# Deferring the last four per-layer-embedding tiles into the start of the gate/up product stream of the FFN

A Trainium2 kernel in Tile, reviewed for correctness before it was run.

## The reference

~~~python
import math
import jax, jax.numpy as jnp
from jax import lax
import numpy as np
D_MODEL = 1024
BATCH = 1
SEQ = 1024
DEPTH = 1
HEAD_DIM = 64
RET_HEADS = 8
ATTN_HEADS = 8
ATTN_KV_HEADS = 2
ATTN_GROUP = ATTN_HEADS // ATTN_KV_HEADS
RET_WIDTH = RET_HEADS * HEAD_DIM
ATTN_WIDTH = ATTN_HEADS * HEAD_DIM
KV_WIDTH = ATTN_KV_HEADS * HEAD_DIM
MIX_WIDTH = RET_WIDTH + ATTN_WIDTH
IN_PROJ_WIDTH = 4 * RET_WIDTH + ATTN_WIDTH + 2 * KV_WIDTH
CHUNK = 128
WINDOW = 128
BLOCK = 128
PLE_DIM = 256
FFN_HIDDEN = ((8 * D_MODEL + 767) // 768) * 256
ALPHA = (2.0 * DEPTH) ** 0.25
BETA = (8.0 * DEPTH) ** -0.25
LN_EPS = 1e-5
GN_EPS = 1e-5
NEG_INF = -1e30
kernel_name = "hybrid_retention_swa_deepnorm_encoder"
def _layer_norm(x, gain, bias):
    xf = x.astype(jnp.float32)
    mu = jnp.mean(xf, axis=-1, keepdims=True)
    var = jnp.mean(jnp.square(xf - mu), axis=-1, keepdims=True)
    return (xf - mu) * lax.rsqrt(var + LN_EPS) * gain.astype(jnp.float32) + bias.astype(jnp.float32)
def _retention_one_direction(q, k, v, log_gamma):
    b, h, s, d = q.shape
    n = s // CHUNK
    q = q.reshape(b, h, n, CHUNK, d)
    k = k.reshape(b, h, n, CHUNK, d)
    v = v.reshape(b, h, n, CHUNK, d)
    idx = jnp.arange(CHUNK, dtype=jnp.float32)
    diff = idx[:, None] - idx[None, :]
    lg = log_gamma[:, None, None]
    decay_in = jnp.where(diff >= 0, jnp.exp(lg * jnp.maximum(diff, 0.0)), 0.0)
    k_decay = jnp.exp(log_gamma[:, None] * (CHUNK - 1.0 - idx)[None, :])
    q_decay = jnp.exp(log_gamma[:, None] * (idx + 1.0)[None, :])
    chunk_decay = jnp.exp(log_gamma * CHUNK)
    scores = jnp.einsum('bhncd,bhnsd->bhncs', q, k) * decay_in[None, :, None]
    y_inner = jnp.einsum('bhncs,bhnse->bhnce', scores, v)
    kv = jnp.einsum('bhnsd,bhnse->bhnde', k * k_decay[None, :, None, :, None], v)
    def step(state, kv_n):
        return state * chunk_decay[None, :, None, None] + kv_n, state
    _, r_prev = lax.scan(step, jnp.zeros((b, h, d, d), q.dtype), jnp.moveaxis(kv, 2, 0))
    r_prev = jnp.moveaxis(r_prev, 0, 2)
    y_cross = jnp.einsum('bhncd,bhnde->bhnce', q * q_decay[None, :, None, :, None], r_prev)
    return (y_inner + y_cross).reshape(b, h, s, d)
def _bidirectional_retention(q, k, v, log_gamma_fwd, log_gamma_bwd, gn_gain, gate):
    b, s, _ = q.shape
    to_heads = lambda t: jnp.transpose(t.astype(jnp.float32).reshape(b, s, RET_HEADS, HEAD_DIM), (0, 2, 1, 3))
    qh, kh, vh = to_heads(q), to_heads(k) * (HEAD_DIM ** -0.5), to_heads(v)
    y_f = _retention_one_direction(qh, kh, vh, log_gamma_fwd)
    flip = lambda t: jnp.flip(t, axis=2)
    y_b = flip(_retention_one_direction(flip(qh), flip(kh), flip(vh), log_gamma_bwd))
    y = y_f + y_b
    mu = jnp.mean(y, axis=-1, keepdims=True)
    var = jnp.mean(jnp.square(y - mu), axis=-1, keepdims=True)
    y = (y - mu) * lax.rsqrt(var + GN_EPS)
    y = jnp.transpose(y, (0, 2, 1, 3)).reshape(b, s, RET_WIDTH) * gn_gain.astype(jnp.float32)
    return y * jax.nn.silu(gate.astype(jnp.float32))
def _alibi_slopes(n_heads):
    return 2.0 ** (-8.0 * (jnp.arange(n_heads, dtype=jnp.float32) + 1.0) / n_heads)
def _windowed_gqa(q, k, v, sink):
    b, s, _ = q.shape
    n = s // BLOCK
    qb = q.astype(jnp.float32).reshape(b, n, BLOCK, ATTN_KV_HEADS, ATTN_GROUP, HEAD_DIM)
    def neighbour_blocks(t):
        tp = jnp.pad(t.astype(jnp.float32).reshape(b, s, ATTN_KV_HEADS, HEAD_DIM),
                     ((0, 0), (BLOCK, BLOCK), (0, 0), (0, 0)))
        tp = tp.reshape(b, n + 2, BLOCK, ATTN_KV_HEADS, HEAD_DIM)
        return jnp.concatenate([tp[:, :-2], tp[:, 1:-1], tp[:, 2:]], axis=2)
    kb, vb = neighbour_blocks(k), neighbour_blocks(v)
    scores = jnp.einsum('bnqhgd,bnshd->bnhgqs', qb, kb) * (HEAD_DIM ** -0.5)
    qi = jnp.arange(BLOCK)
    kj = jnp.arange(3 * BLOCK)
    dist = jnp.abs(kj[None, :] - BLOCK - qi[:, None])
    key_pos = jnp.arange(n)[:, None] * BLOCK - BLOCK + kj[None, :]
    valid = (dist <= WINDOW)[None] & ((key_pos >= 0) & (key_pos < s))[:, None, :]
    slopes = _alibi_slopes(ATTN_HEADS).reshape(ATTN_KV_HEADS, ATTN_GROUP)
    alibi = -slopes[:, :, None, None] * dist.astype(jnp.float32)[None, None]
    scores = jnp.where(valid[None, :, None, None], scores + alibi[None, None], NEG_INF)
    sink_l = sink.astype(jnp.float32).reshape(ATTN_KV_HEADS, ATTN_GROUP)[None, None, :, :, None, None]
    m = jnp.maximum(jnp.max(scores, axis=-1, keepdims=True), sink_l)
    e = jnp.exp(scores - m)
    denom = jnp.sum(e, axis=-1, keepdims=True) + jnp.exp(sink_l - m)
    probs = e / denom
    out = jnp.einsum('bnhgqs,bnshd->bnqhgd', probs, vb)
    return out.reshape(b, s, ATTN_WIDTH)
def setup_inputs(seed: int = 0) -> dict:
    key = jax.random.key(seed)
    ks = jax.random.split(key, 18)
    nrm = lambda k, shape, scale: jax.random.normal(k, shape, jnp.float32) * scale
    base_log2 = -5.0 - jnp.arange(RET_HEADS, dtype=jnp.float32)
    return {
        "x": nrm(ks[0], (BATCH, SEQ, D_MODEL), 1.0),
        "p": nrm(ks[1], (DEPTH, BATCH, SEQ, PLE_DIM), 1.0),
        "w_in": nrm(ks[2], (DEPTH, D_MODEL, IN_PROJ_WIDTH), D_MODEL ** -0.5),
        "ret_decay_fwd": base_log2[None] + nrm(ks[3], (DEPTH, RET_HEADS), 0.1),
        "ret_decay_bwd": base_log2[None] + nrm(ks[4], (DEPTH, RET_HEADS), 0.1),
        "ret_gn_gain": 1.0 + nrm(ks[5], (DEPTH, RET_WIDTH), 0.02),
        "attn_sink": nrm(ks[6], (DEPTH, ATTN_HEADS), 0.5),
        "w_out": nrm(ks[7], (DEPTH, MIX_WIDTH, D_MODEL), BETA * MIX_WIDTH ** -0.5),
        "ln1_gain": 1.0 + nrm(ks[8], (DEPTH, D_MODEL), 0.02),
        "ln1_bias": nrm(ks[9], (DEPTH, D_MODEL), 0.02),
        "w_ffn_gate": nrm(ks[10], (DEPTH, D_MODEL, FFN_HIDDEN), D_MODEL ** -0.5),
        "w_ffn_up": nrm(ks[11], (DEPTH, D_MODEL, FFN_HIDDEN), D_MODEL ** -0.5),
        "w_ffn_down": nrm(ks[12], (DEPTH, FFN_HIDDEN, D_MODEL), BETA * FFN_HIDDEN ** -0.5),
        "w_ple_proj": nrm(ks[13], (DEPTH, PLE_DIM, D_MODEL), BETA * PLE_DIM ** -0.5),
        "w_ple_gate": nrm(ks[14], (DEPTH, D_MODEL, D_MODEL), D_MODEL ** -0.5),
        "ln2_gain": 1.0 + nrm(ks[15], (DEPTH, D_MODEL), 0.02),
        "ln2_bias": nrm(ks[16], (DEPTH, D_MODEL), 0.02),
    }
def reference(x, p, w_in, ret_decay_fwd, ret_decay_bwd, ret_gn_gain, attn_sink, w_out,
              ln1_gain, ln1_bias, w_ffn_gate, w_ffn_up, w_ffn_down, w_ple_proj, w_ple_gate,
              ln2_gain, ln2_bias):
    split_points = [RET_WIDTH, 2 * RET_WIDTH, 3 * RET_WIDTH, 4 * RET_WIDTH,
                    4 * RET_WIDTH + ATTN_WIDTH, 4 * RET_WIDTH + ATTN_WIDTH + KV_WIDTH]
    h = x.astype(jnp.float32)
    for i in range(DEPTH):
        u = jnp.einsum('bsd,de->bse', h, w_in[i].astype(jnp.float32))
        rq, rk, rv, rg, aq, ak, av = jnp.split(u, split_points, axis=-1)
        lg_f = jnp.log1p(-jnp.exp2(ret_decay_fwd[i].astype(jnp.float32)))
        lg_b = jnp.log1p(-jnp.exp2(ret_decay_bwd[i].astype(jnp.float32)))
        y_ret = _bidirectional_retention(rq, rk, rv, lg_f, lg_b, ret_gn_gain[i], rg)
        y_att = _windowed_gqa(aq, ak, av, attn_sink[i])
        mix = jnp.einsum('bse,ed->bsd', jnp.concatenate([y_ret, y_att], axis=-1),
                         w_out[i].astype(jnp.float32))
        h = _layer_norm(ALPHA * h + mix, ln1_gain[i], ln1_bias[i])
        g = jnp.einsum('bsd,df->bsf', h, w_ffn_gate[i].astype(jnp.float32))
        up = jnp.einsum('bsd,df->bsf', h, w_ffn_up[i].astype(jnp.float32))
        ffn = jnp.einsum('bsf,fd->bsd', jax.nn.silu(g) * up, w_ffn_down[i].astype(jnp.float32))
        ple = jnp.einsum('bsr,rd->bsd', p[i].astype(jnp.float32), w_ple_proj[i].astype(jnp.float32))
        ple_gate = jax.nn.sigmoid(jnp.einsum('bsd,de->bse', h, w_ple_gate[i].astype(jnp.float32)))
        h = _layer_norm(ALPHA * h + ffn + ple_gate * ple, ln2_gain[i], ln2_bias[i])
    return h.astype(x.dtype)
_drawn_inputs = setup_inputs
def setup_inputs(seed=0):
    import zlib
    import numpy as np
    out = dict(_drawn_inputs(seed))
    spreads = {}
    factors = {'ret_gn_gain': 8.0,
     'attn_sink': 8.0,
     'ln1_gain': 2.96,
     'ln1_bias': 2.809,
     'ln2_gain': 2.864,
     'ln2_bias': 2.858}
    for name, (base, spread) in spreads.items():
        noise = np.random.default_rng([zlib.crc32(name.encode()), seed]).standard_normal(out[name].shape)
        drawn = base * np.exp(spread * noise) if base else spread * noise
        out[name] = __import__('jax').numpy.asarray(drawn.astype(out[name].dtype))
    for name, factor in factors.items():
        out[name] = (out[name] * factor).astype(out[name].dtype)
    return out
~~~

## The kernel before

This version passed the check below.

Parts that the change does not touch are left out, as marked.

~~~python
import concourse.bass as bass
import concourse.tile as tile
from concourse import mybir
F32 = mybir.dt.float32
F32R = mybir.dt.float32r
AF = mybir.ActivationFunctionType
ALU = mybir.AluOpType
AX = mybir.AxisListType
PSUM = bass.MemoryType.PSUM
P = 128
S = 1024
D = 1024
KT = D // P
NT = S // P
HF = 512
NPAIR = 4
HID = 2816
NHID = HID // P
ALPHA = 2.0 ** 0.25
EPS = 1e-5
NKT = 3 * P
WARM = 7
NSC = 4
C_ID, C_DP, C_DN = 0, 128, 256
C_QF, C_QB, C_BASE = 384, 512, 640
C_KF, C_KB, C_MH, C_TWO, C_BD = 1024, 1025, 1026, 1027, 1028
C_W = 1030
C_MF, C_MB = 1030, 1158
def layer(tc, xT, xn, w_first, w_mt, w_rv, w_out, w_pg, w_pe, pT, w_gu, w_dn,
# ... lines 30 to 35 left out
    cp = ent(tc.tile_pool(name="cp", bufs=1))
    ps = ent(tc.tile_pool(name="ps", bufs=2, space=PSUM))
    dr = ent(tc.tile_pool(name="dr", bufs=1, space=bass.MemoryType.DRAM))
    zd = dr.tile([NT, P, D], F32, name="zd")
    ad = dr.tile([NHID // 2, 4, P, 2, HF], F32, name="ad")
    ws = [dr.tile([2, P, D], F32, name=f"ws{k}") for k in range(4)]
    cstack = ent(contextlib.ExitStack())
    big = cstack.enter_context(tc.tile_pool(name="big", bufs=1))
    wp = cstack.enter_context(tc.tile_pool(name="wp", bufs=4))
# ... lines 45 to 48 left out
    def bank(tag, shape=(P, HF)):
        return ps.tile(list(shape), F32, tag=tag, bufs=NB[tag], name=nm("b" + tag))
    NB = {"mm": 2, "s": 2, "t": 2, "o": 2}
    ring = [t for k in range(4) for t in NB if k < NB[t]]
    rot = [0]
    def anybank(shape=(P, HF)):
        rot[0] += 1
        return bank(ring[rot[0] % 8], shape)
    def split(raw, hi, lo):
        act.activation(hi, raw, AF.Copy)
# ... lines 59 to 64 left out
    def cmm(key, *args, **kw):
        ins = pe.matmul(*args, **kw)
        if key in last:
            tc.add_manual_dep(ins.ins, last[key], mybir.DependencyInfo(
                mybir.DependencyClass.NoSync, mybir.DependencyReason.DATA), reason="accumulation order")
        last[key] = ins.ins.name
    def rawt(w):
        return wp.tile([P, w], F32, tag="raw", bufs=2, name=nm("raw"))
    def unit(src, pl=None, tag="w", cut=1):
        r = rawt(HF)
        sp.dma_start(r, src)
        t = (pl or wp).tile([P, 2, HF], F32R, tag=tag, bufs=4, name=nm("w"))
        split(r, t[:, 0, :], t[:, 1, :])
        return t
    def unit2(src, pl=None, tag="w"):
# ... lines 80 to 82 left out
        for i in range(2):
            t = (pl or wp).tile([P, 2, HF], F32R, tag=tag, bufs=4, name=nm("w"))
# ... lines 85 to 87 left out
    def big16(shape=(P, 2, 2, S)):
        return big.tile(list(shape), F32R, tag="H", bufs=4, name=nm("H"))
    bp = cstack.enter_context(contextlib.ExitStack())
    bpool = bp.enter_context(tc.tile_pool(name="bp", bufs=1))
    def bt(shape, tag, bufs=None, dt=F32):
        return bpool.tile(list(shape), dt, tag=tag, bufs=bufs, name=nm(tag))
    zero = bt([P, HF], "sq", 1, mybir.dt.bfloat16)
    pool.memset(zero, 0.0)
    zb = bank("o")
    for _ in range(WARM):
        pe.matmul(zb, zero[:, :P], zero, start=True, stop=True)
    xr4 = bt([P, 4, S], "rv")
    xraw = [xr4[:, k, :] for k in range(4)] + [bt([P, S], t) for t in ("pt", "qq", "av")] + [bt([P, S], "rkq", 3)]
    xs = []
    st = {}
    for (m, h), t in zip([(m, h) for m in range(4) for h in range(2)], [t for t in ("mm", "s", "t", "o") for _ in range(NB[t])]):
        st[m, h] = bank(t)
    wf = []
    with tc.manual_schedule(engines={mybir.EngineType.DVE, mybir.EngineType.SP}):
        for kt in range(KT):
# ... lines 108 to 111 left out
            if kt == 0:
# ... lines 113 to 118 left out
                def first_w(j):
                    wt_ = wp.tile([P, 2, HF], F32R, tag="w", bufs=4, name=nm("w"))
# ... lines 121 to 140 left out
    cst = cp.tile([P, C_W], F32, name="cst")
    sp.dma_start(cst, consts[:, 0:C_W])
    masks = cp.tile([P, 2, P], mybir.dt.bfloat16, name="masks")
# ... lines 144 to 147 left out
    skb = cp.tile([P, 8], F32, name="skb")
    sp.dma_start(skb, sink.partition_broadcast(P))
    gn = cp.tile([P, 4], F32, name="gn")
    sp.dma_start(gn, gng)
    rr = cp.tile([P, 24], F32, name="rr")
# ... lines 153 to 155 left out
    lt = cp.tile([P, 4, 24], F32, name="lt")
# ... lines 157 to 166 left out
    lg = cp.tile([P, 24], F32, name="lg")
    dve.scalar_tensor_tensor(lg, rr, -1.0, t_, ALU.mult, ALU.mult)
    kd = cp.tile([P, 2, 8], F32, name="kd")
    act.activation(kd[:, 0, :], lg[:, 0:8], AF.Exp, scale=cst[:, C_KF:C_KF + 1])
    act.activation(kd[:, 1, :], lg[:, 8:16], AF.Exp, scale=cst[:, C_KB:C_KB + 1])
    cd = cp.tile([P, 8], F32, name="cd")
# ... lines 173 to 213 left out
    def mtile(idx, evac):
# ... lines 215 to 217 left out
        def step(h, kt):
            if kt == 0:
                hold["b"] = bank("mm")
            b, w = hold["b"], hold["w"][kt // 4]
            c = slice((kt % 4) * P, (kt % 4 + 1) * P)
# ... lines 223 to 227 left out
    def enqueue(tiles):
# ... lines 229 to 231 left out
        for f in tiles[0][0]:
            f()
        for n, (_, steps) in enumerate(tiles):
            if n + 1 < len(tiles):
                for k, f in enumerate(tiles[n + 1][0]):
                    steps[2 * k] = lambda f=f, g=steps[2 * k]: both(f, g)
            queue.extend(steps)
# ... lines 239 to 244 left out
    def av_turn(h):
        tb = bank("t", (P, 4, P))
        for j in range(4):
            pe.transpose(tb[:, j, :], avt[h][:, j * P:(j + 1) * P], ident)
        act.activation(av[:, 4 * h:4 * h + 4, :], tb, AF.Copy)
    rv = bt([P, NT, HF], "rv")
    def proj_rv():
        wr = []
        def load(kt):
            r = rawt(HF)
            sp.dma_start(r, w_rv[kt])
            t = big.tile([P, 2, HF], F32R, tag="A", bufs=8, name=nm("A")) if kt < 6 else \
                bt([P, 2, HF], ("pt", "qq")[kt - 6], dt=F32R)
            split(r, t[:, 0, :], t[:, 1, :])
            wr.append(t)
        hold = {}
        def step(t, kt):
            if kt == 0:
                hold["b"] = bank("mm")
            b = hold["b"]
            c = slice(t * P, (t + 1) * P)
# ... lines 266 to 273 left out
    class Retention:
        def __init__(self, i, y):
            self.i, self.y = i, y
            self.rk, self.rq, _ = pairs[i]
            self.A = [bt([P, NT - 1, P], f"kv{d}") for d in range(2)]
            self.kdec, self.pt, self.qq, self.ym = {}, {}, {}, {}
            self.qd = bt([P, 2, P], "qd")
            for d, c in ((0, C_QF), (1, C_QB)):
# ... lines 282 to 289 left out
        def keys(self, q):
            i = self.i
            tb = bank("t", (P, 2, P))
            for j in range(2):
                n = 2 * q + j
# ... lines 295 to 302 left out
        def kv(self, q):
            b = bank("t", (P, 2, 2, P))
            js = [[j for j in range(2) if 2 * q + j != (7, 0)[d]] for d in range(2)]
            for d in range(2):
# ... lines 307 to 323 left out
        def scores(self, hh):
            pt = self.pt[hh] = bt([P, 2, 4, P], "pt")
            bb = [bank("s", (P, 4, P)) for _ in range(2)]
            for j in range(4):
                c = slice((4 * hh + j) * P, (4 * hh + j + 1) * P)
# ... lines 329 to 331 left out
            for h in range(2):
                dve.tensor_tensor(pt[:, h], bb[h], self.dt[:, h, :].unsqueeze(1).to_broadcast([P, 4, P]), ALU.mult)
            qq = self.qq[hh] = bt([P, 2, 4, P], "qq")
            for d in range(2):
                dve.tensor_tensor(qq[:, d], self.rq[:, hh * HF:(hh + 1) * HF].rearrange("p (n c) -> p n c", n=4),
                                  self.qd[:, d, :].unsqueeze(1).to_broadcast([P, 4, P]), ALU.mult)
        def out(self, hh, js):
            i = self.i
            if js[0] == 0:
                self.o = bank("o", (P, 4, P))
            o, pt, qq = self.o, self.pt[hh], self.qq[hh]
            for j in js:
                n = 4 * hh + j
                cr = [(qq[:, d, j, :], self.A[d][:, (n - 1, n)[d], :]) for d in range(2) if n != (0, 7)[d]]
                def inner(h, start, stop):
                    e = slice(64 * h, 64 * h + 64)
                    pe.matmul(o[:, j, e], pt[:, h, j, :], rv[:, n, i * P + 64 * h:i * P + 64 * h + 64],
                              start=start, stop=stop)
                if len(cr) == 2:
# ... lines 351 to 373 left out
        def turn(self, hh):
            ymf = self.ym[hh].rearrange("p (n h) e -> p n (h e)", h=2)
            tb = bank("t", (P, 4, P))
            for j in range(4):
                pe.transpose(tb[:, j, :], ymf[:, j, :], ident)
# ... lines 379 to 382 left out
    class Attention:
        def __init__(self, i, y):
            self.i, self.y, self.qs = i, y, pairs[i][2]
            self.st, self.sc, self.pt, self.o = {}, {}, {}, {}
        def scores(self, n):
            i, qs = self.i, self.qs
# ... lines 389 to 399 left out
            for g in range(2):
                b = bank("s")
                pe.matmul(b[:, :nk], qs[g][:, qc], k1[g][:, lo * P:hi * P], start=True, stop=False)
                pe.matmul(b[:, :nk], qs[g][:, qc], kz[g][:, lo * P:hi * P], start=False, stop=True)
# ... lines 404 to 412 left out
        def turn(self, n):
            lo, hi = span(n)
            self.pt[n] = []
            for g in range(2):
                tb = bank("t", (P, 4, P))
                for kb in range(hi - lo):
                    pe.transpose(tb[:, kb, :], self.sc[n][g][:, kb * P:(kb + 1) * P], ident)
                p_ = bt([P, 3, P], "ptr", 4)
                act.activation(p_[:, :hi - lo, :], tb[:, :hi - lo, :], AF.Copy)
                self.pt[n].append(p_)
        def values(self, n):
            hh, j = divmod(n, 4)
            lo, hi = span(n)
            if j == 0:
                self.o[hh] = bank("o", (P, 4, P))
            for kb in range(hi - lo):
                for g in range(2):
                    pe.matmul(self.o[hh][64 * g:64 * g + 64, j, :], av[:, lo + kb, 64 * g:64 * g + 64],
                              self.pt[n][g][:, kb, :], start=kb == 0, stop=kb == hi - lo - 1)
            if j == 3:
                act.activation(self.half(hh), self.o[hh], AF.Copy)
# ... lines 434 to 436 left out
    def ytile(k):
        ys[k] = big.tile([P, S], F32, tag="A", bufs=8, name=nm("y"))
# ... lines 439 to 480 left out
    F = None
    with tc.manual_schedule(engines={mybir.EngineType.PE}):
# ... lines 483 to 490 left out
        K, C, N = (lambda q: (r.keys, q)), (lambda q: (r.kv, q)), (lambda q: (r.norm, q))
        Q, X = (lambda q: (r.scores, q)), (lambda q: (r.turn, q))
        Y = lambda hh, k: (r.out, hh, (2 * k, 2 * k + 1))
# ... lines 494 to 508 left out
    cpool = cstack.enter_context(tc.tile_pool(name="cpool", bufs=1, reuse_waits="tile"))
    def ct(shape, tag, bufs=None, dt=F32):
        return cpool.tile(list(shape), dt, tag=tag, bufs=bufs, name=nm(tag))
    order = [0, 1, 2, 3, 4, 5, 7, 6]
    yT = []
    for n, k in enumerate(order):
        if n % 2 == 0:
            yp = big16()
# ... lines 517 to 551 left out
    HB = {}
    def hslot(i, j):
        HB[i, j] = ct([P, 2, 4, HF], ("h2", "h3", "h0a", "h0b")[2 * j + i], dt=F32R)
    def to_hT(t):
        tt = slice((t % 4) * P, (t % 4 + 1) * P)
        for q in range(2):
            hh = HB[q, t // 4]
            tb = bank("to"[q], (P, 4, P))
            for j in range(4):
                k = 4 * q + j
# ... lines 562 to 581 left out
    def new_acc():
        accs.append(big.tile([P, D], F32, tag="A", bufs=8, name=nm("acc")))
        stts.append(ct([P, 16], "stt", 8))
    bs = {(t, h): bank(ring[2 * t + h]) for t in range(4) for h in range(2)}
    for kt in range(KT):
        for t in range(4):
# ... lines 588 to 597 left out
    for t in range(4, NT):
        new_acc()
        bb = [bank(k) for k in ("mm", "s")]
        for kt in range(KT):
            for h in range(2):
# ... lines 603 to 622 left out
            ts += unit2(src[q], *((wp, "w") if k % 2 == 0 else (cpool, "u")))
        return ts
    def mm3c(o, lh, ll, rh, rl, start, stop):
        pe.matmul(o, lh, rh, start=start, stop=False, skip_group_check=True)
        pe.matmul(o, lh, rl, start=False, stop=False, skip_group_check=True)
        pe.matmul(o, ll, rh, start=False, stop=stop, skip_group_check=True)
    TT = {}
    hi = lambda i, j, c: HB[i, j][:, 0, c, :].bitcast(F32)
    lo = lambda i, j, c: HB[i, j][:, 1, c, :].bitcast(F32)
    qs_ = [slice(2 * q, 2 * q + 2) for q in range(2)]
    def atile():
        return big.tile([P, 2, HF], F32, tag="A", bufs=8, name=nm("f"))
    def put(n, x, c):
        split(x, TT[n][:, 0, c, :], TT[n][:, 1, c, :])
    xs3 = [atile() for _ in range(2)]
    def t3():
        TT[3] = big16((P, 2, 4, HF))
        for q, e in enumerate((dve, pool)):
            x, c = xs3[q], qs_[q]
            e.tensor_tensor(x, hi(0, 0, c), hi(1, 0, c), ALU.subtract)
            e.tensor_tensor(x, x, lo(0, 0, c), ALU.add)
            e.tensor_tensor(x, x, lo(1, 0, c), ALU.subtract)
        for q in range(2):
            put(3, xs3[q], qs_[q])
    def less(x, i, j, c, y):
        dve.tensor_tensor(x, hi(i, j, c), y, ALU.subtract)
        dve.tensor_tensor(x, x, lo(i, j, c), ALU.add)
    def t2(q):
        if q == 0:
            TT[2] = big16((P, 2, 4, HF))
        less(xs3[q], 0, 1, qs_[q], xs3[q])
        put(2, xs3[q], qs_[q])
    xs1 = []
    def t1(q):
        if q == 0:
            TT[1] = big16((P, 2, 4, HF))
        xs1.append(ct([P, 2, HF], "ln", 2))
        less(xs1[q], 1, 0, qs_[q], xs3[q])
        put(1, xs1[q], qs_[q])
    def t4(q):
        if q == 0:
            TT[4] = ct([P, 2, 4, HF], "h2", dt=F32R)
        less(xs3[q], 1, 1, qs_[q], xs3[q])
        put(4, xs3[q], qs_[q])
    MS, TO = ("mm", "mm", "s", "s"), ("t", "t", "o", "o")
    LEFT = {1: lambda: HB[0, 1], 2: lambda: HB[1, 1], 3: lambda: HB[1, 0], 4: lambda: TT[4], 5: lambda: TT[1],
            6: lambda: TT[2], 7: lambda: TT[3]}
    nprod = [0]
    def prod(p, bs, start, stop, side=()):
        w, L = pg(p, nprod[0]), LEFT[p]()
        nprod[0] += 1
        for kt in range(4):
            for k in range(4):
                c = slice(k * P, (k + 1) * P)
                mm3c(bs[k], L[:, 0, kt, c], L[:, 1, kt, c], w[kt][:, 0, :], w[kt][:, 1, :],
                     start and kt == 0, stop and kt == 3)
            if kt < len(side):
                side[kt]()
    def banks(tags):
        return [bank(t) for t in tags]
    def quad():
        ts = [atile() for _ in range(2)]
        return [ts[k // 2][:, k % 2, :] for k in range(4)]
    def ptile(t):
        r = ct([P, 2 * P], "pr", 2)
        sp.dma_start(r, pT[t])
        pt = ct([P, 2, 2 * P], "p", 1, F32R)
        split(r, pt[:, 0, :], pt[:, 1, :])
        return pt
    def embed(t, h, pt, b2, f):
        for q in range(2):
            c = slice(q * P, (q + 1) * P)
            mm3(b2, pt[:, 0, c], pt[:, 1, c], wpe[:, h, 0, q * HF:(q + 1) * HF], wpe[:, h, 1, q * HF:(q + 1) * HF],
                q == 0, q == 1)
        dve.tensor_tensor(f, f, b2, ALU.mult)
        pool.dma_start(zd[t][:, h * HF:(h + 1) * HF], f, accum_op=ALU.add)
    with tc.manual_schedule(engines={mybir.EngineType.PE}):
        t3()
        bs = banks(MS)
        prod(3, bs, True, True, [lambda: to_hT(4), lambda: None, lambda: to_hT(5)])
        v = quad()
        for k in range(4):
            act.activation(v[k], bs[k], AF.Copy)
        bs = banks(MS)
        prod(7, bs, True, True, [lambda: to_hT(6), lambda: None, lambda: to_hT(7)])
        u = quad()
        for k in range(4):
            act.activation(u[k], bs[k], AF.Copy)
        bs = banks(TO)
        prod(1, bs, True, False)
        for k in range(4):
            dve.tensor_tensor(u[k], u[k], bs[k], ALU.subtract)
            dve.tensor_tensor(v[k], v[k], bs[k], ALU.add)
        t2(0)
        t2(1)
        prod(2, bs, False, True)
        f = quad()
        for k in range(4):
            act.activation(f[k], bs[k], AF.Sigmoid)
        b2 = banks(MS)
        for k in range(4):
            embed(4 + k, 0, ptile(4 + k), b2[k], f[k])
        t1(0)
        t4(0)
        by = banks(TO)
        prod(6, by, True, False)
        f = quad()
        for k in range(4):
            dve.tensor_tensor(f[k], u[k], by[k], ALU.add)
        t1(1)
        t4(1)
        bs = banks(MS)
        prod(4, bs, True, True)
        for k in range(4):
            dve.tensor_tensor(f[k], f[k], bs[k], ALU.add)
            act.activation(f[k], f[k], AF.Sigmoid)
        prod(5, by, False, True)
        for k in range(4):
            dve.tensor_tensor(v[k], v[k], by[k], ALU.subtract)
            act.activation(v[k], v[k], AF.Sigmoid)
            dve.tensor_tensor(u[k], u[k], by[k], ALU.add)
            act.activation(u[k], u[k], AF.Sigmoid)
        b2 = banks(MS)
        for k in range(4):
            embed(4 + k, 1, ptile(4 + k), b2[k], f[k])
        for k in range(4):
            pt = ptile(k)
            embed(k, 0, pt, bank("to"[k % 2]), v[k])
            embed(k, 1, pt, bank(("mm", "s")[k % 2]), u[k])
    RIGHT = {1: HB[0, 1], 2: HB[1, 1], 3: HB[1, 0], 4: TT[4], 5: TT[1], 6: TT[2], 7: TT[3]}
    sarena = big16((P, 8, 2, HF // 2)).bitcast(F32).rearrange("p a b c -> p a (b c)")
    ptags = ("mm", "s", "t", "o")
    def pair_tile():
        return big.tile([P, 2, HF], F32, tag="A", bufs=8, name=nm("ev"))
    stores = []
    class Pair:
        def __init__(self, n):
            self.n = n
            self.raw, self.ops, self.bank, self.ev, self.s = {}, {}, {}, {}, {}
        def load(self, m):
            for i in range(2):
                r = rawt(2 * HF) if i == 0 else ct([P, D], "ln", 2)
                sp.dma_start(r, w_gu[2 * self.n + i, m])
                for j in range(2):
                    self.raw[m, i, j] = r[:, j * HF:(j + 1) * HF]
        def s_sums(self, m, part=(0, 1)):
            a = lambda i, j: self.raw[m, i, j]
            s = self.s[m] = [sarena[:, 4 * m + k, :] for k in range(4)]
            if 0 in part:
                pool.tensor_tensor(s[1], a(1, 0), a(1, 1), ALU.add)
                pool.tensor_tensor(s[0], s[1], a(0, 0), ALU.subtract)
            if 1 in part:
                pool.tensor_tensor(s[2], a(1, 0), a(0, 0), ALU.subtract)
                pool.tensor_tensor(s[3], a(0, 1), s[0], ALU.subtract)
        def prep(self, p, m, k):
            src = {1: lambda: self.raw[m, 0, 0], 2: lambda: self.raw[m, 0, 1], 4: lambda: self.raw[m, 1, 1],
                   5: lambda: self.s[m][1], 6: lambda: self.s[m][0], 7: lambda: self.s[m][2],
                   3: lambda: self.s[m][3]}[p]()
            t = wp.tile([P, 2, HF], F32R, tag="w", bufs=4, name=nm("w")) if k % 2 == 0 else ct([P, 2, HF], "u", 4, F32R)
            split(src, t[:, 0, :], t[:, 1, :])
            self.ops[p, m] = t
        def mm(self, p, m):
            g = {1: 0, 2: 0, 6: 1, 7: 1, 4: 1, 5: 2, 3: 2}[p]
            first = p in (1, 6, 5)
            if first:
                self.bank[g, m] = bank(ptags[(3 * self.n + g) % 4])
            b, w, r = self.bank[g, m], self.ops[p, m], RIGHT[p]
            for kt in range(4):
                c = slice(kt * P, (kt + 1) * P)
                mm3c(b, w[:, 0, c], w[:, 1, c], r[:, 0, kt, :], r[:, 1, kt, :], first and kt == 0, kt == 3)
        def finish(self, name, m):
            c = self.ev[name]
            if m == 0:
                act.activation(c[:, 0, :], c[:, 0, :], AF.Silu)
            else:
                pool.tensor_tensor(c[:, 1, :], c[:, 0, :], c[:, 1, :], ALU.mult)
        def asum(self, dst, left, right, op):
            pool.tensor_tensor(self.ev[dst][:, 0, :], left, right, op)
        def post(self, p, m, k):
            ev, X, Y, Z = self.ev, self.bank.get((0, m)), self.bank.get((1, m)), self.bank.get((2, m))
            def get(name):
                if m == 0:
                    ev[name] = pair_tile()
                return ev[name][:, m, :]
            def add(name, left, right):
                dve.tensor_tensor(get(name), ev[left][:, m, :], right, ALU.add)
            a = lambda name: ev[name][:, 1, :]
            s = lambda name: ev[name][:, 0, :]
            wait = 2 if self.n < NP - 1 else 8
            if p == 1:
                act.activation(get("s1"), X, AF.Copy)
            elif p == 6:
                add("u2", "s1", Y)
            elif p == 2:
                c = get("c11")
                if m == 0:
                    act.activation(c, X, AF.Silu)
                else:
                    dve.tensor_tensor(c, ev["c11"][:, 0, :], X, ALU.mult)
            elif p == 7:
                add("u3", "s1", Y)
                add("c22", "u3", Z)
                self.finish("c22", m)
            elif p == 4:
                add("c21", "s1", Y)
                self.finish("c21", m)
                if m:
                    self.asum("c21", a("c21"), a("c11"), ALU.subtract)
                    stores.append((k + wait, lambda: sp.dma_start(ad[self.n, 2, :, 0, :], s("c21"))))
                    self.asum("c11", s("c21"), a("c22"), ALU.subtract)
                    stores.append((k + wait, lambda: sp.dma_start(ad[self.n, 0], ev["c11"])))
                    self.asum("c22", a("c22"), a("c21"), ALU.subtract)
                    stores.append((k + wait, lambda: sp.dma_start(ad[self.n, 3], ev["c22"])))
            elif p == 3:
                add("c12", "u2", Z)
                self.finish("c12", m)
                if m:
                    self.asum("c12", a("c12"), s("c11"), ALU.add)
                    stores.append((k + wait, lambda: sp.dma_start(ad[self.n, 1], ev["c12"])))
    NP = NHID // 2
    gunits = []
    pairs2 = [Pair(n) for n in range(NP)]
    def g_unit(n, p, m, k):
        pr = pairs2[n]
        def prep():
            if p == 1:
                pr.load(m)
            pr.prep(p, m, k)
            if p == 1:
                if n:
                    pr.s_sums(m)
                else:
                    pr.s_sums(m, (0,))
                    if m:
                        pr.s_sums(0, (1,))
                        pr.s_sums(1, (1,))
        return prep, lambda: pr.mm(p, m), lambda: pr.post(p, m, k)
    for n in range(NP):
        for p in (1, 6, 5, 2, 7, 4, 3) if n else (1, 2, 6, 5, 7, 4, 3):
            for m in range(2):
                gunits.append(g_unit(n, p, m, len(gunits)))
    SEG = [list(range(0, 5)), list(range(5, NP))]
    AIN = {1: (3, 1), 2: (1, 1), 3: (1, 0), 4: (0, 1), 5: (2, 0), 6: (0, 0), 7: (3, 0)}
    rings = {"op": [], "a": [], "chain": [], "b": []}
    turn = {k: 0 for k in rings}
    def slot(ring):
        r = rings[ring]
        turn[ring] += 1
        return r[(turn[ring] - 1) % len(r)]
    def arena(ring, t, n):
        rings[ring] += [t[:, k] for k in range(n)]
    def arenas_a():
        arena("a", rawt(2 * HF).rearrange("p (a b) -> p a b", a=2), 2)
        arena("a", rawt(2 * HF).rearrange("p (a b) -> p a b", a=2), 2)
# ... lines 877 to 924 left out
    def load_acc():
        accd.append(big.tile([P, D], F32, tag="A", bufs=8, name=nm("acc")))
# ... lines 927 to 941 left out
    LAST = 3
# ... lines 943 to 960 left out
            x = half(t, h)
            dve.scalar_tensor_tensor(x, x, stts[t][:, 12:13], ln2[0][:, hs[h]], ALU.add, ALU.mult)
    def scale(t):
        for h in range(2):
            x = half(t, h)
            dve.scalar_tensor_tensor(x, x, stts[t][:, 15:16], ln2[1][:, hs[h]], ALU.mult, ALU.add)
            sp.dma_start(out[tile_of(t)][:, hs[h]], x)
    def ln2_steps(t):
        x, stt = accd[t], stts[t]
        def first():
            rstd(t)
            pool.tensor_tensor(stt[:, 11:12], stt[:, 15:16], stt[:, 12:13], ALU.mult)
        def second():
            act.activation(x, x, AF.Identity, bias=stt[:, 11:12], scale=stt[:, 15:16])
        def third():
            dve.tensor_tensor(x, x, ln2[0], ALU.mult)
            pool.dma_start(x, ln2[1], accum_op=ALU.add)
        return first, second, third
    def tail(products):
        bs = dbank[len(SEG) - 1, GRP[4]]
        for t in range(4):
            products(t)
            if t:
                rstd(t - 1)
            addto(t, 0, bs[t], done=True)
            var(t)
            if t < LAST:
                if t:
                    scale(t - 1)
                center(t)
        rstd(LAST)
        scale(LAST - 1)
        center(LAST)
        scale(LAST)
    GRP = {1: 0, 2: 0, 5: 1, 3: 1, 6: 2, 7: 2, 4: 2}
    def dpost(p, s, t):
        last = s == len(SEG) - 1
        b = dbank[s, GRP[p]][t]
        if p == 1:
            if s == 0:
                if t % 2 == 0:
                    R.append([wp.tile([P, 2, HF], F32, tag="w", bufs=4, name=nm("R")) for _ in range(2)])
                act.activation(R[t // 2][0][:, t % 2], b, AF.Copy)
            else:
                r, n = (x[:, t % 2] for x in R[t // 2])
                dve.tensor_tensor(r, r, b, ALU.add)
                act.activation(n, r, AF.Copy, scale=-1.0)
                for tt, h, x in ((t, 0, r), (t + 4, 1, n), (t, 1, n)):
                    later.append([lambda o=half(tt, h), x=x: pool.dma_start(o, x, accum_op=ALU.add)])
        elif p == 2:
            addto(t + 4, 0, b, done=last)
        elif p == 5:
            addto(t, 1, b)
        elif p == 6:
            addto(t + 4, 1, b, ALU.subtract)
        elif p == 3:
            addto(t + 4, 1, b, done=last)
            if last and t == 3:
                steps = []
                for u in range(4, NT):
                    var(u)
                    steps.append(ln2_steps(u))
                for j in range(6):
                    later.append([steps[j - i][i] for i in range(3) if 0 <= j - i < 4])
                later.append([lambda u=u: sp.dma_start(out[tile_of(u)], accd[u]) for u in range(4, NT)])
        elif p == 7:
            addto(t, 1, b, ALU.subtract, done=last)
        else:
            addto(t, 0, b)
    seq = [(1, 0), (5, 0), (2, 0), (3, 0), (6, 0), (1, 1), (7, 0), (2, 1), (4, 0), (5, 1), (6, 1), (3, 1), (7, 1), (4, 1)]
    which = {(0, 0): 0, (0, 1): 1, (0, 2): 0, (1, 0): 1, (1, 1): 1, (1, 2): 0}
    sets = (("s", "t"), ("o", "mm"))
    dunits = []
    def d_units(p, s):
        k, first, grp, last = (s, GRP[p]), p in (1, 5, 6), SEG[s], (p, s) == seq[-1]
        def mm(n):
            if first and n == grp[0]:
                tg = sets[which[k]]
                dbank[k] = [bank(tg[t // 2]) for t in range(4)]
            if not last:
                dmm(p, n, k, range(4), first and n == grp[0], n == grp[-1])
            elif n == grp[-1]:
                def products(t):
                    for q in grp:
                        dmm(p, q, k, [t], False, q == n)
                while later:
                    pop()
                tail(products)
        def post(n):
            if n == grp[-1] and not last:
                for t in range(4):
                    dpost(p, s, t)
        for n in grp:
            dunits.append((lambda n=n: dload(p, n), lambda n=n: dprep(p, n), lambda n=n: mm(n), lambda n=n: post(n)))
    for p, s in seq:
        d_units(p, s)
    NG, ND = len(gunits), len(dunits)
    ln2 = []
    done = [0, 0, 0]
    def ahead(what, upto):
        units = gunits if what == 2 else dunits
        while done[what] < min(upto, len(units)):
            units[done[what]][what % 2]()
            done[what] += 1
    def load_ln2():
        for j in range(2):
            g = ct([P, D], "u", 4)
            sp.dma_start(g, lnp[2 + j].partition_broadcast(P))
            ln2.append(g)
    def d_step(k):
        dunits[k][2]()
        dunits[k][3]()
        if later and k < ND - 6:
            pop()
        while stores and stores[0][0] <= NG + k:
            stores.pop(0)[1]()
        pa = min(10, 5 + k // 3)
        ahead(0, k + 1 + pa + 4)
        ahead(1, k + 1 + pa)
        if k in (2, 3, 4, 5, 8, 9, 10, 11):
            load_acc()
        if k == ND - 24:
            load_ln2()
    ET = mybir.EngineType
    with tc.manual_schedule(engines={ET.PE, ET.DVE, ET.Activation, ET.Pool, ET.SP}):
        ahead(2, 4)
        for k in range(NG):
            gunits[k][1]()
            gunits[k][2]()
            ahead(2, k + 1 + min(8, 4 + k))
            while stores and stores[0][0] <= k:
                stores.pop(0)[1]()
            j = k + 1 - NG
            if j == -6:
                arenas_a()
                op_arena(ct([P, 4, 2, HF], "h0a", dt=F32R))
                op_arena(big16((P, 4, 2, HF)))
                op_arena(big16((P, 4, 2, HF)))
                arena("chain", ct([P, 8, HF], "h0b"), 8)
            if j == -4:
                op_arena(big16((P, 4, 2, HF)))
                arena("b", big.tile([P, 8, HF], F32, tag="H", bufs=4, name=nm("H")), 8)
            if j >= -6:
                ahead(0, j + 7)
            if j >= -4:
                ahead(1, j + 5)
        arena("chain", ct([P, 8, HF], "h2"), 8)
        op_arena(ct([P, 4, 2, HF], "h3", dt=F32R), 4)
        rings["op"] += [ct([P, 2, HF], "u", 4, F32R) for _ in range(2)]
        for k in range(ND):
            d_step(k)
    es.close()
def const_table():
    import numpy as np
    c = np.zeros((P, C_MB + P), np.float32)
    s = np.arange(P, dtype=np.float32)[:, None]
    k = np.arange(P, dtype=np.float32)[None, :]
    c[:, C_ID:C_ID + P] = np.eye(P)
    c[:, C_DP:C_DP + P] = np.maximum(k - s, 0)
    c[:, C_DN:C_DN + P] = np.maximum(s - k, 0)
    c[:, C_MF:C_MF + P] = k >= s
    c[:, C_MB:C_MB + P] = k <= s
    c[:, C_BD:C_BD + 2] = np.arange(2)[None, :] == (s // 64)
    c[:, C_QF:C_QF + P] = k + 1
    c[:, C_QB:C_QB + P] = P - k
    d = np.abs(np.arange(NKT, dtype=np.float32)[None, :] - P - s)
    c[:, C_BASE:C_BASE + NKT] = np.where(d <= P, -d, np.float32(-1e33))
    c[:, C_KF] = P - 1 - s[:, 0]
    c[:, C_KB] = s[:, 0]
    c[:, C_MH] = -0.5
    c[:, C_TWO] = 2.0
    return c
def kernel(**inputs):
    import numpy as np
    import concourse.bacc as bacc
    from concourse.bass_utils import run_bass_kernel_spmd
    a = {k: np.asarray(v) for k, v in inputs.items()}
    w = a["w_in"][0]
    RQ, RK, RV, RG, AQ, AK, AV = 0, 512, 1024, 1536, 2048, 2560, 2688
    def cols(c, n=P):
        return w[:, c:c + n]
    def aqt(i):
        return np.concatenate([cols(AQ + 64 * i, 64), cols(AQ + 64 * (4 + i), 64)], axis=1)
    def mt(m):
        return m.reshape(KT, P, P).transpose(1, 0, 2).reshape(P, KT * P)
    x = a["x"][0]
    wo = a["w_out"][0]
    rows = []
    for i in range(4):
        rows.append(wo[i * P:(i + 1) * P])
        rows.append(np.concatenate([wo[512 + 64 * i:576 + 64 * i], wo[768 + 64 * i:832 + 64 * i]], axis=0))
    mts = [mt(cols(AV))]
    for i in range(1, 4):
        mts += [mt(cols(RK + i * P)), mt(cols(RQ + i * P)), mt(aqt(i))]
    mts += [mt(cols(RG + i * P)) for i in range(4)]
    wg, wu = a["w_ffn_gate"][0], a["w_ffn_up"][0]
    df, db = a["ret_decay_fwd"][0], a["ret_decay_bwd"][0]
    sk = a["attn_sink"][0]
    arrays = {
        "xT": x.T.reshape(KT, P, S),
        "xn": x.reshape(NT, P, 2, HF).transpose(0, 2, 1, 3),
        "w_first": np.concatenate([aqt(0), cols(AK), cols(RK), cols(RQ)], axis=1).reshape(4, 2, P, HF).transpose(0, 2, 1, 3).reshape(4, P, 2 * HF),
        "w_mt": np.stack(mts),
        "w_rv": cols(RV, 512).reshape(KT, P, HF),
        "w_out": np.stack([rows[k] for k in (0, 1, 2, 3, 4, 5, 7, 6)]),
        "w_pg": a["w_ple_gate"][0].reshape(4, 2, P, 2, HF).transpose(3, 0, 2, 1, 4).reshape(2, 4, P, 2 * HF),
        "w_pe": a["w_ple_proj"][0].reshape(2, P, 2, HF).transpose(2, 1, 0, 3).reshape(2, P, 2 * HF),
        "pT": a["p"][0, 0].reshape(NT, P, 2, P).transpose(0, 3, 2, 1).reshape(NT, P, 2 * P),
        "w_gu": np.stack([np.stack([mt(wg[:, j * P:(j + 1) * P]), mt(wu[:, j * P:(j + 1) * P])]) for j in range(NHID)]),
        "w_dn": a["w_ffn_down"][0].reshape(NHID, P, D),
        "consts": const_table(),
        "dec_b": np.concatenate([df, db]),
        "dec_c": np.stack([np.concatenate([df[h::2], db[h::2]]) for h in range(2)]),
        "sink": np.stack([sk[:4], sk[4:]], axis=1).reshape(8),
        "gng": a["ret_gn_gain"][0].reshape(4, P).T,
        "lnp": np.concatenate([a["ln1_gain"], a["ln1_bias"], a["ln2_gain"], a["ln2_bias"]], axis=0),
    }
    nc = bacc.Bacc("TRN2", target_bir_lowering=False, num_devices=1, dynamic_dma_scratch_size=1024)
    feed, args = {}, {}
    for k, v in arrays.items():
        v = np.ascontiguousarray(v)
        feed["in_" + k] = v
        args[k] = nc.dram_tensor("in_" + k, v.shape, mybir.dt.from_np(v.dtype), kind="ExternalInput").ap()
    args["out"] = nc.dram_tensor("out_y", (NT, P, D), F32, kind="ExternalOutput").ap()
    with tile.TileContext(nc) as tc:
        layer(tc, **args)
    r = run_bass_kernel_spmd(nc, [feed], core_ids=[0])
    return r.results[0]["out_y"].reshape(1, S, D)
~~~

## The change

The embedding products for token tiles 0 to 3 used to close the gate-product block, and the FFN stream began only after them. The change wraps them in `embed_last(k)` and calls it among the first FFN units. The first weight loads, splits and sums of the Strassen-like gate/up products then overlap the embedding matmuls, and the tensor engine has work while operands are prepared. Two of the calls come before the stream, one ahead of `ahead(2, 2)` and one between it and `ahead(2, 4)`, and two follow the matmuls of units 0 and 1.

~~~diff
--- before.py
+++ after.py
@@ -744,12 +744,12 @@
             act.activation(u[k], u[k], AF.Sigmoid)
         b2 = banks(MS)
         for k in range(4):
             embed(4 + k, 1, ptile(4 + k), b2[k], f[k])
-        for k in range(4):
-            pt = ptile(k)
-            embed(k, 0, pt, bank("to"[k % 2]), v[k])
-            embed(k, 1, pt, bank(("mm", "s")[k % 2]), u[k])
+    def embed_last(k):
+        pt = ptile(k)
+        for h, f in enumerate((v[k], u[k])):
+            embed(k, h, pt, bank("to"[h]), f)
     RIGHT = {1: HB[0, 1], 2: HB[1, 1], 3: HB[1, 0], 4: TT[4], 5: TT[1], 6: TT[2], 7: TT[3]}
     sarena = big16((P, 8, 2, HF // 2)).bitcast(F32).rearrange("p a b c -> p a (b c)")
     ptags = ("mm", "s", "t", "o")
     def pair_tile():
@@ -1082,11 +1082,16 @@
         if k == ND - 24:
             load_ln2()
     ET = mybir.EngineType
     with tc.manual_schedule(engines={ET.PE, ET.DVE, ET.Activation, ET.Pool, ET.SP}):
+        embed_last(0)
+        ahead(2, 2)
+        embed_last(1)
         ahead(2, 4)
         for k in range(NG):
             gunits[k][1]()
+            if k < 2:
+                embed_last(2 + k)
             gunits[k][2]()
             ahead(2, k + 1 + min(8, 4 + k))
             while stores and stores[0][0] <= k:
                 stores.pop(0)[1]()
~~~

## The check

The check is the build for the chip, then a run in the instruction-level simulator with its race detector on. The run must end, and the outputs must be finite and agree with the reference within bounds. The ways it can end:

A. it passes
B. a data race: two accesses to the same memory (SBUF, PSUM or DRAM) that nothing orders, a PSUM bank conflict among them
C. a semaphore race: a wait that different increments can meet, or an increment or clear that is not ordered with a wait and can change what the wait sees
D. deadlock or hang: instructions wait on each other for ever, whether the build finds the cycle, the simulator stops, or the run times out
E. NaN or inf turns up in an output or on the way
F. wrong values: finite, but they differ from the reference by more than the check allows
G. a read of memory that was never written or still holds another tile's data, or an access out of bounds
H. the build refuses the kernel: no space, an operand or instruction that the hardware rules do not allow, or a check of the builder such as low-precision accumulation
I. the chip stops the program with an error

## The review, before the run

**Order in the new place.** The moved code ran in a block that fixed only PE order. It now runs under `tc.manual_schedule(engines={ET.PE, ET.DVE, ET.Activation, ET.Pool, ET.SP})`, so five queues follow program order. Any slot wait must therefore be satisfied by instructions that no blocked queue holds back.

**PSUM banks.** `embed_last` takes `bank("to"[h])`. The earlier holders `by = banks(TO)` are freed by the DVE adds into `u[k]`. The third call reuses the banks of the first, freed by `dve.tensor_tensor(f, f, b2, ALU.mult)`. Units 0 and 1 use "mm" (`ptags[(3*0+0)%4]`), and "t" is next wanted at p=5. Safe.

**Tag "A" (8 slots).** `v` and `u` hold four slots for longer. `xs3` and the last `f` free four, enough for the `s1` and `c11` pair tiles. Safe.

**"p" (1 slot) and "pr" (2 slots).** Each `ptile` follows the previous call's matmuls in code order. Safe.

**zd.** The accumulating DMAs hit the same rows as before and precede `load_acc`. Tile orders them. Values and indices are unchanged, and `v` and `u` are not rebound in the code shown.

**Tag "H" (4 slots of 16 KiB per partition).** `wpe` is allocated in lines not shown. Its indexing `wpe[:, h, 0, q * HF:(q + 1) * HF]`, with lo at index 1, gives [P, 2, 2, 1024] in 4-byte words. That is 16 KiB, exactly the default `big16()` shape.

A separate 16 KiB buffer does not fit:
- H takes 64, A 32, raw 8 and w 16.
- h2/h3/h0a/h0b take 64 and u 16.
- ln takes 8, pr and p 4, and constants about 6.
- The sum is about 218 KiB of the 224 that the Trainium skill's SBUF page gives, and 16 more would exceed it.

The four `h` slots are also occupied by `HB[1,0]`, `HB[0,1]`, `HB[1,1]` and `TT[4]`. So `wpe` sits in "H" beside `TT[1]`, `TT[2]` and `TT[3]`. Those three stay live through `RIGHT` for the whole gate/up phase.

`sarena = big16(...)` is then a fifth "H" tile. It can be placed only when `wpe` is released, after its last reader. In the old order every reader of `wpe` preceded the first write of `sarena`. Now the last reader is `embed_last(3)`.

**Tracing the queues.**
- `ahead(2, 2)` runs prep of unit 0, whose `pr.s_sums(m, (0,))` issues `pool.tensor_tensor(s[1], ...)` into `sarena`. Pool must wait for `wpe`. The later zd DMAs queue behind it, which alone is harmless.
- `embed_last(1)`, units 0 to 3 (p=1 and p=2, raw operands only), `mm` of unit 0 and `embed_last(2)` need nothing from `sarena`.
- At k=0, `ahead(2, k + 1 + min(8, 4 + k))` is `ahead(2, 5)`, so unit 4 is prepared. For n=0 the order is `(1, 2, 6, ...)`, so unit 4 is (p=6, m=0) with source `self.s[m][0]`, a slice of `sarena`. Its `act.activation(hi, raw, AF.Copy)` waits on Pool.
- Only at k=1 does `embed_last(3)` come. Its `ptile(3)` needs an Activation copy, queued behind unit 4's copy.

The cycle is closed. Activation waits for Pool's sum, Pool waits for the slot of `wpe`, and `wpe` waits for PE's reads in `embed_last(3)`. Those reads wait for the Activation copy of `pt`. Moving `embed_last(3)` before `ahead(2, 5)` would break it; as written, nothing does. The scheduler cannot reorder listed engines, so the build should report the slot deadlock.

**Least trust.** `sarena`'s first write ahead of the last `wpe` read. The residual doubt is the hidden allocation of `wpe`.

A 10%, B 1%, C 1%, D 83%, E 0.5%, F 1%, G 1%, H 2%, I 0.5%

Forecast: D

## The result

The version deadlocked.

~~~text
DeadlockException: Deadlock detected!
Tile H779_4884 (needed by I-4917, InstTensorTensor from kernel.py::772) is waiting for a slot of tag 'H' of pool 'big' (bufs=4); all of that tag's slots are held by H666_4130, H671_4143, H714_4442, H735_4577.
Tile raw822_5135 (needed by I-5136, InstDMACopy from kernel.py::765) is waiting for a slot of tag 'raw' of pool 'wp' (bufs=2); all of that tag's slots are held by raw784_4910, raw787_4919.
If the tiles on a line above must be live at the same time, raise bufs= for their tag or give some of them another tag.
  line 1190, in kernel: with tile.TileContext(nc) as tc:
~~~

## The repair

A later version passed the same check. Against the failing version:

~~~diff
--- before.py
+++ after.py
@@ -845,23 +845,18 @@
     def g_unit(n, p, m, k):
         pr = pairs2[n]
         def prep():
             if p == 1:
                 pr.load(m)
             pr.prep(p, m, k)
             if p == 1:
                 if n:
                     pr.s_sums(m)
-                else:
-                    pr.s_sums(m, (0,))
-                    if m:
-                        pr.s_sums(0, (1,))
-                        pr.s_sums(1, (1,))
         return prep, lambda: pr.mm(p, m), lambda: pr.post(p, m, k)
     for n in range(NP):
         for p in (1, 6, 5, 2, 7, 4, 3) if n else (1, 2, 6, 5, 7, 4, 3):
             for m in range(2):
                 gunits.append(g_unit(n, p, m, len(gunits)))
     SEG = [list(range(0, 5)), list(range(5, NP))]
     AIN = {1: (3, 1), 2: (1, 1), 3: (1, 0), 4: (0, 1), 5: (2, 0), 6: (0, 0), 7: (3, 0)}
     rings = {"op": [], "a": [], "chain": [], "b": []}
     turn = {k: 0 for k in rings}
@@ -1083,20 +1078,24 @@
             load_ln2()
     ET = mybir.EngineType
     with tc.manual_schedule(engines={ET.PE, ET.DVE, ET.Activation, ET.Pool, ET.SP}):
         embed_last(0)
         ahead(2, 2)
         embed_last(1)
         ahead(2, 4)
         for k in range(NG):
             gunits[k][1]()
-            if k < 2:
-                embed_last(2 + k)
+            if k == 0:
+                embed_last(2)
+                embed_last(3)
+                for part in range(2):
+                    for m in range(2):
+                        pairs2[0].s_sums(m, (part,))
             gunits[k][2]()
             ahead(2, k + 1 + min(8, 4 + k))
             while stores and stores[0][0] <= k:
                 stores.pop(0)[1]()
             j = k + 1 - NG
             if j == -6:
                 arenas_a()
                 op_arena(ct([P, 4, 2, HF], "h0a", dt=F32R))
                 op_arena(big16((P, 4, 2, HF)))
~~~

## Which parts matter

Each of these was run through the same check:

- only the part of the repair at lines 1092 to 1093 (from `if k < 2:`) of the failing version: passed the check

## Why

The fault is that `embed_last(3)` comes too late: it follows instructions that cannot run until `embed_last(3)` itself has run.

**Code order in the failing version**
1. `embed_last(0)`.
2. `ahead(2, 2)` prepares units 0 and 1. Unit 0's `pr.s_sums(m, (0,))` issues `pool.tensor_tensor(s[1], a(1, 0), a(1, 1), ALU.add)`. Counting from the hunk header, this statement is line 772. Unit 0 issues it first, and it is the first write of `sarena`, a tile of tag "H". This is the waiter.
3. `embed_last(1)`, then `ahead(2, 4)`, which prepares units 2 and 3.
4. Trip k=0: the matmuls of unit 0, `embed_last(2)`, the post of unit 0, then `ahead(2, k + 1 + min(8, 4 + k))`, which is `ahead(2, 5)` and prepares unit 4.
5. Trip k=1: the matmuls of unit 1, then `embed_last(3)`.

**The slot.** "H" has four slots. `TT[1]`, `TT[2]` and `TT[3]` occupy three, and `RIGHT` keeps them in use into the last pair of the gate/up products. The fourth holder must go before `sarena` gets a place. The allocation of `wpe` is not printed, but the on-chip tiles `embed_last` reads are `r` ("pr"), `pt` ("p"), `f` ("A"), a PSUM bank and `wpe`. Moving that call cured the build, so the fourth holder is `wpe`, and its last reader is `embed_last(3)`.

**The cycle.** For n=0 the order `(1, 2, 6, 5, 7, 4, 3)` makes unit 4 the pair (p=6, m=0), whose source is `self.s[m][0]`.
- Its `act.activation(hi, raw, AF.Copy)` waits for Pool's sum.
- Pool waits for the slot of `wpe`.
- `wpe` waits for the matmuls of `embed_last(3)`.
- Those matmuls wait for the Activation copy of `ptile(3)`, which is queued behind unit 4's copy.

The listed engines run in code order, so nothing can step around this.

**The second line of the message** follows from the first. In pair 0 only units 0 and 1 load, so they hold the two "raw" slots. Pool's blocked sums still have to read both. Unit 14, the first of pair 1, asks for the third "raw" tile. `ahead` reaches it at k=6 (7 + 8 = 15), and SP runs on to it because its earlier loads have their slots.

**The repair.** The part replacing `if k < 2:` passed alone. It calls `embed_last(2)` and `embed_last(3)` at k=0, before `ahead(2, 5)`. The copy of `ptile(3)` then precedes unit 4's copy, PE finishes with `wpe`, the slot frees and Pool proceeds. This removes the cycle rather than silencing the report.

In that partial version unit 0's prep still asks for `sarena` before `embed_last(1)`. An early request on Pool, with zd DMAs queued behind it, is therefore not fatal by itself.

The other part, removing the `else:` branch in `g_unit`, is not needed for the cure. It drops sums that would otherwise be computed twice, and leaves Pool free for the zd DMAs until `embed_last(3)` has been issued.

Within the passing part, the added `s_sums` calls cannot help, since the earlier request on Pool stands unchanged. Moving `embed_last(3)` alone should suffice: not run.

**Not settled.** Which printed "H" name is `wpe` is not shown. Nor is the engine that makes the low half in `split`. It is not Pool, or the partial version would have blocked as well.

## On a chip

The build stops, so no program reaches a chip. If the same order and waits were emitted, the chip would hang too: Activation, Pool and PE would each wait on another, and the Trainium skill's page on debugging hangs names an unsatisfiable set of waits as a usual cause. This rests on that page and on the code order; no chip run is shown.

## The review in hindsight

The review was right, in both letter and mechanism. The deciding step was to place `sarena` as a fifth "H" tile and then walk the Activation queue: "Its `ptile(3)` needs an Activation copy, queued behind unit 4's copy."

It inferred the hidden tag of `wpe` from its indexing and a space sum, and the passing part confirms that inference. It also held that the zd DMAs queued behind Pool's wait are "harmless" alone, and that moving `embed_last(3)` before `ahead(2, 5)` would break the cycle. The part run on its own, which also adds `s_sums` calls, agrees with both.

One weak spot: the space sum of about 218 KiB is set against 224, while the skill's SBUF page gives about 208 usable after a 16 KiB descriptor scratch. The sum needed the kernel's `dynamic_dma_scratch_size=1024` as its justification. The stall on "raw" was not foreseen, but it is only a consequence.

## What to carry to other kernels

When work is moved later past the start of the next phase, list the slots its operands still hold and find the next tile that wants one of them. Then walk each fixed-order engine queue from that tile's first write to the moved last reader. If no other slot of the tag is free or can come free first, and anything in between depends on the new tile and sits ahead, in the same queue, of something the last reader needs, the build deadlocks. The early slot request alone was not the fault here: the partial repair passed with it still in place.
